# A change to a kernel

A Trainium2 kernel in raw Bass. Each change is traced through the code before it is run; then its result is given, and at the end why.

## The inputs

From the reference program:

~~~python
D_MODEL = 1024
BATCH = 1
SEQ = 256
DEPTH = 2
HEAD_DIM = 64
N_HEADS_A = 16
N_HEADS_B = 16
N_KV_GROUPS_B = 4
HEADS_PER_GROUP = N_HEADS_B // N_KV_GROUPS_B
Q_BLOCK = 128
ROPE_THETA = 500000.0
ROPE_DIM = HEAD_DIM // 4
CMP_BLOCK = 64
SEL_BLOCK = CMP_BLOCK
N_SELECT = 16
WINDOW = 512
SEL_Q_CHUNK = 64
CMP_HIDDEN = 256
N_EXPERTS = 64
TOP_K = 8
D_EXPERT = 256
D_SHARED = 256
ROUTED_SCALE = 2.5
MOE_BLOCK = 256
N_A_LAYERS = DEPTH // 2
N_B_LAYERS = DEPTH - N_A_LAYERS
EPS = 1e-6
FORCE_SCORE = 1e4
kernel_name = 'fox_nsa_yoco_moe_adaln_trunk'
~~~

The reference program's inputs, by name, type and shape:

~~~text
x: float32 [1, 256, 1024]
c: float32 [1, 1024]
positions: int32 [1, 256]
w_ada: float32 [2, 1024, 6144]
b_ada: float32 [2, 6144]
norm_mix: float32 [2, 1024]
norm_ffn: float32 [2, 1024]
w_in_a: float32 [1, 1024, 3088]
b_f_a: float32 [1, 16]
qnorm_a: float32 [1, 64]
knorm_a: float32 [1, 64]
w_o_a: float32 [1, 1024, 1024]
norm_kv: float32 [1024]
w_ada_kv: float32 [1024, 2048]
b_ada_kv: float32 [2048]
w_kv_b: float32 [1024, 1536]
pe_cmp_k: float32 [64, 64]
pe_cmp_v: float32 [64, 64]
w_cmp_k1: float32 [4096, 256]
w_cmp_k2: float32 [256, 64]
w_cmp_v1: float32 [4096, 256]
w_cmp_v2: float32 [256, 64]
knorm_b: float32 [3, 64]
w_in_b: float32 [1, 1024, 1072]
b_gate_b: float32 [1, 48]
qnorm_b: float32 [1, 64]
w_o_b: float32 [1, 1024, 1024]
w_router: float32 [2, 1024, 64]
b_router: float32 [2, 64]
w_exp_gate: float32 [2, 64, 1024, 256]
w_exp_up: float32 [2, 64, 1024, 256]
w_exp_down: float32 [2, 64, 256, 1024]
w_sh_gate: float32 [2, 1024, 256]
w_sh_up: float32 [2, 1024, 256]
w_sh_down: float32 [2, 256, 1024]
~~~

## The kernel

This version passes the check below. Parts that the changes do not touch are left out, as marked.

~~~python
from contextlib import ExitStack
import numpy as np
import concourse.bass as bass
from concourse import mybir
F32 = mybir.dt.float32
I32 = mybir.dt.int32
ALU = mybir.AluOpType
ACT = mybir.ActivationFunctionType
AX = mybir.AxisListType
P = 128
D = 1024
SEQ = 256
NT = SEQ // P
KC = D // P
DH = 64
H = 16
# ... lines 17 to 21 left out
NB = SEQ // CMP
N_EXP = 64
# ... lines 24 to 30 left out
SLOTS = 14
# ... lines 32 to 50 left out
VECTORS = 14
# ... lines 52 to 71 left out
U_EXPERTS = [AT["experts0", 0], AT["experts1", 0]]
# ... lines 73 to 79 left out
class Steps:
    def __init__(self, eng, step):
        self.eng, self.step, self.count = eng, step, {}
    def __call__(self, ins, sem=None):
        sem = sem or self.step
# ... lines 85 to 90 left out
def build(nc, a, out):
    with ExitStack() as ctx:
        def sb(name, shape, dt=F32):
            return ctx.enter_context(nc.sbuf_tensor(name, shape, dt))
        sems = {}
        def sem(name):
            if name not in sems:
                sems[name] = ctx.enter_context(nc.semaphore(name))
            return sems[name]
        PS = ctx.enter_context(nc.psum_tensor("PS", [P, 8, 512], F32))
# ... lines 101 to 103 left out
        uT = sb("uT", [P, KC, SEQ])
        vectors = sb("vectors", [P, VECTORS, KC])
        columns = sb("columns", [P, (VECTORS + 6) * KC])
# ... lines 107 to 111 left out
        ident = sb("ident", [P, P])
        ones = sb("ones", [P, P])
        upto = sb("upto", [P, P])
        before = sb("before", [P, P])
# ... lines 116 to 122 left out
        cos_t = sb("cos_t", [P, NT, ROPE_HALF])
        sin_t = sb("sin_t", [P, NT, ROPE_HALF])
        gain_qa = sb("gain_qa", [P, DH])
# ... lines 126 to 133 stand in the diff
        w_forget = sb("w_forget", [P, KC, H])
        partition_no = sb("partition_no", [P, 1])
# ... lines 136 to 141 stand in the diff
        slot_ranked, weight_ranked = ranked[:, 0], ranked[:, 1]
        capacity = sb("capacity", [N_EXP, 1])
# ... lines 144 to 149 left out
        def cut(at, shape):
            n = int(np.prod(shape))
            v = scratch[:, at:at + n]
            names = " ".join(f"d{i}" for i in range(len(shape)))
            return v if len(shape) == 1 else v.rearrange(f"p ({names}) -> p {names}", **{
                f"d{i}": s for i, s in enumerate(shape)})
        qT = cut(0, [KC, SEQ])
        kT_a = cut(2048, [KC, SEQ])
        forget_keys = cut(4096, [KC, SEQ])
        v_a = cut(6144, [NT, H, DH + 1])
        q_rows = cut(2048, [NT, D])
        kT_b = cut(4096, [2, G, SEQ])
        v_b = cut(6144, [2, NT, G, DH + 1])
        S0 = 9216
# ... lines 164 to 170 left out
        doubled = [cut(S0, [NT, G, 2, DH]), cut(S0 + 1024, [NT, G, 2, DH])]
# ... lines 172 to 182 left out
        v_diag = cut(S0 + 2048, [H, DH])
        cmp_buf = cut(S0, [NT, H * NB])
        cmp_T = cut(S0 + 256, [SEQ])
        visible = cut(S0 + 512, [NT, NB])
        hidden_mask = cut(S0 + 528, [NT, NB])
        uT_flat = uT[:, :, :].rearrange("p k t -> p (k t)")
        pT = uT_flat[:, 4 * SEQ:8 * SEQ]
        F0 = 8224
# ... lines 191 to 197 stand in the diff
            return rows.rearrange("p t (a b c) -> p t a b c", a=2, b=2)[:, :, :, 1, 0:H]
        x_pair = [cut(0, [KC, P]), cut(1024, [KC, P])]
        one_hot = [cut(2048, [NT, P]), cut(2304, [NT, P])]
        hot_w = cut(2560, [NT, P])
        turned_sb = [cut(2816, [512]), cut(S0 + 1184, [512])]
# ... lines 203 to 209 left out
        sh_act = cut(5504, [2, SEQ])
        sh_hid = cut(6016, [2, SEQ])
        scores = cut(6528, [NT, N_EXP])
        chosen_by = cut(6656, [NT, N_EXP])
        replaced = cut(6784, [NT, N_EXP])
        routed = cut(6912, [NT, N_EXP])
        top8 = cut(7168, [NT, 8])
        rsum = cut(7184, [NT])
        w_router = cut(7200, [KC, N_EXP])
# ... lines 219 to 232 left out
        params = sem("params_loaded")
# ... lines 234 to 257 left out
        logits_out, scores_read, scores_shifted = sem("logits_out"), sem("scores_read"), sem("scores_shifted")
# ... lines 259 to 274 left out
            return U_EXPERTS[layer] + GROUP_AT[g] + half * len(GROUPS[g]) + i
        def down_unit(layer, g, i):
# ... lines 277 to 283 stand in the diff
        routing = {n: sem(n) for n in ROUTING_SEMS}
        PER_GROUP = {"onehot_ready": 1, "gathered": 2, "x_ready": 2, "gu_half_out": 1, "gu_out": 1, "gate_ready": 1, "hid_ready": 1,
                     "hot_w_ready": 1, "turned": 1, "turned_copied": 1, "y_out": 2, "y_ready": 2}
# ... lines 287 to 290 left out
        OF_ITEM = {"gathered": ("more_products", 4, 1), "gu": ("more_products", 4, 2), "turned": ("more_products", 4, 3),
# ... lines 292 to 298 left out
        def pe_turn_rows(pe_, src, ready, what, banks_free=()):
# ... lines 300 to 313 left out
        def act_copy_turned(done, dst, what):
            for b in range(KC // 2):
                done.eng.wait_ge(rows_turned, 4 * TURNED.index(what) + b + 1)
                done(done.eng.activation(dst[:, 2 * b:2 * b + 2, :].rearrange("p k t -> p (k t)"),
                                         PS[:, b, :], ACT.Copy), rows_copied)
        def act_modulate(done, what, v):
            done.eng.wait_ge(vectors_ready, 1 + [0, 1, 1, 2, 2][MODULATED.index(what)])
            for b in (0, 2):
                done.eng.wait_ge(rows_turned, 4 * TURNED.index(what) + b + 1)
                for k in (2 * b, 2 * b + 1):
                    done.eng.activation(uT[:, k, :], PS[:, b, (k % 2) * SEQ:(k % 2 + 1) * SEQ], ACT.Identity,
                                        bias=vectors[:, v, k:k + 1], scale=vectors[:, v + 1, k:k + 1]
                                        ).then_inc(modulated_act, 1)
        def dve_modulate(done, what, v):
            for b in (1, 3):
                done.eng.wait_ge(rows_turned, 4 * TURNED.index(what) + b + 1)
                for k in (2 * b, 2 * b + 1):
                    done.eng.tensor_scalar(uT[:, k, :], PS[:, b, (k % 2) * SEQ:(k % 2 + 1) * SEQ],
# ... lines 332 to 337 stand in the diff
            for t in range(NT):
                for k in range(KC):
                    mm = pe_.matmul(PS[:, bank, t * UC:(t + 1) * UC], lhs[:, k, t * P:(t + 1) * P],
# ... lines 341 to 348 left out
        def pe_ada_columns(pe_, j, rows):
            c0 = 2 * (j if j < ADA_FIRST else j - ADA_FIRST if j < ADA_EARLY else j - ADA_EARLY)
            part = ada_acc(j)
            return [pe_.matmul(PS[:, ADA_COLUMNS, c0 + c:c0 + c + 1], part[:, c * P:(c + 1) * P], rows,
# ... lines 353 to 390 left out
        def dve_ada_products(done, j):
            mine = ada_units("vector")
            v = mine.index(j)
            sums = ada_acc(j)
# ... lines 395 to 435 left out
        def pe_attention(pe_, kind, batches, keys, values):
            b0 = BATCHES_FROM[kind]
            def logits(b):
                br, t, g = batches[b]
                w = width(t)
                if b >= 2:
                    pe_.wait_ge(scores_read, b0 + b - 1)
                o = logit_banks(b).rearrange("p (half pair) w -> p half pair w", half=2)
                for i in range(2):
                    pair = 2 * g + i
                    for half in range(2):
                        rows = slice(half * DH, (half + 1) * DH)
                        mm = pe_.matmul(o[:, half, i, 0:w], qT[rows, pair, t * P:(t + 1) * P],
                                        keys(br, pair)[rows, 0:w], start=True, stop=(kind != "fox"))
                    if kind == "fox":
                        for half in range(2):
                            rows = slice(half * DH, (half + 1) * DH)
# ... lines 453 to 487 left out
        def act_attention(done, kind, batches):
# ... lines 489 to 496 left out
            for b, (br, t, g) in enumerate(batches):
                w = width(t)
                eng.wait_ge(scores_shifted, b0 + b + 1)
                for i in range(4):
                    p = softmax_in[b % 3][:, i * w:(i + 1) * w]
                    eng.activation(p, p, ACT.Exp, bias=stats[:, b % 3, 4 + i:5 + i]).then_inc(probs_ready, 1)
# ... lines 503 to 545 left out
        def act_row_norms_by_columns(done, tag, quarters_ready):
# ... lines 547 to 555 left out
            for t in range(NT):
                ins = act.activation(small[:, 68 + t:69 + t], small[:, 64 + t:65 + t], ACT.Sqrt,
                                     bias=small[:, 66 + t:67 + t])
            done(ins, row_roots)
            act_scale_row(act, tag)
        def act_scale_row(act, tag):
            act.wait_ge(row_scales, NORMED.index(tag) + 1)
            act.activation(u[:, 1, :], h[:, 1, :], ACT.Copy, scale=small[:, 71:72]).then_inc(rows_normed, 1)
# ... lines 564 to 570 left out
        def dve_add_rows(done, cols, banks, gate_row, ready=None):
# ... lines 572 to 577 left out
        def act_head_squares(done, tag, i, n, bank, squares=squares):
# ... lines 579 to 585 left out
        def dve_head_norm(done, tag, i, bank, dst, gain_row, ready, squares=squares):
# ... lines 587 to 595 left out
            for t in range(NT):
                done(eng.tensor_tensor(dst[:, t], x[:, 4 * t:4 * t + 4, :],
                                       small[:, 88 + 4 * t:92 + 4 * t].unsqueeze(2).to_broadcast([P, 4, DH]),
                                       ALU.mult))
            for t in range(NT):
                done(eng.tensor_tensor(dst[:, t], dst[:, t], gain_row.unsqueeze(1).to_broadcast([P, 4, DH]),
                                       ALU.mult), ready if t == NT - 1 else None)
        def dve_rope(done, x, n_heads, tmp, ready):
# ... lines 604 to 606 left out
            for t in range(NT):
                x1, x2 = x[:, t, :, 0:ROPE_HALF], x[:, t, :, ROPE_HALF:2 * ROPE_HALF]
                c = cos_t[:, t, :].unsqueeze(1).to_broadcast([P, n_heads, ROPE_HALF])
                s = sin_t[:, t, :].unsqueeze(1).to_broadcast([P, n_heads, ROPE_HALF])
# ... lines 611 to 613 left out
                done(eng.tensor_tensor(td, x1, s, ALU.mult))
                done(eng.tensor_tensor(x1, ta, tb, ALU.subtract))
                done(eng.tensor_tensor(x2, tc, td, ALU.add), ready if t == NT - 1 else None)
# ... lines 617 to 622 stand in the diff
        ranked_ps = PS[:, Y0, 0:2 * NT * N_EXP]
        order_ps = PS[0:1, Y0, 256:256 + N_EXP]
        count_ranked_ps = PS[E64, Y0, 320:321]
        end_ps = PS[E64, Y0 + 1, 0:1]
        n_items_ps = PS[0:1, Y0 + 1, 1:2]
        item_rank_ps = PS[0:1, Y0 + 1, 128:128 + MAX_ITEMS]
        item_base_ps = PS[0:1, Y0 + 1, 192:192 + MAX_ITEMS]
        count_col, rank_col, key_e, n_over, end_col, begin_col, base_col = (e_cols[E64, i:i + 1] for i in range(7))
        def gather_bank(g, half):
            return Y0 + 1 if half and g > 1 else GATHER
        def pe_gather(pe_, hot, chunks, bank=GATHER):
            w = 512 // len(chunks)
            for i, k in enumerate(chunks):
                for t in range(NT):
                    mm = pe_.matmul(PS[:, bank, i * w:(i + 1) * w], u[:, t, k * P:(k + 1) * P],
# ... lines 638 to 655 left out
        def pe_turn(pe_):
            for t in range(NT):
                pe_.transpose(PS[:, GU, 256 + t * P:256 + (t + 1) * P], hot_w[:, t, :], ident[:, :])
            for j in range(2):
                mm = pe_.transpose(PS[:, GU, j * P:(j + 1) * P], h_rows[:, j * P:(j + 1) * P], ident[:, :])
            return mm
        def pe_combine(pe_, hot_wT, rows, half):
            for t in range(NT):
                mm = pe_.matmul(OUT[t][:, half * 512:(half + 1) * 512], hot_wT[0:rows, t * P:(t + 1) * P],
                                y_rows[0:rows, half * 512:(half + 1) * 512], start=False, stop=False,
# ... lines 666 to 672 left out
        def pe_moe(pe_, layer):
            m = moe_sem[layer]
            n_sh = AT[f"shared{layer}", 0]
            tag = f"ffn{layer}"
# ... lines 677 to 688 stand in the diff
                    mm = pe_.matmul(PS[:, 4 + i // 2, (i % 2) * SEQ:(i % 2 + 1) * SEQ],
                                    slot(n_sh + i // 2)[:, k, (i % 2) * P:(i % 2 + 1) * P], uT[:, k, :],
# ... lines 691 to 694 left out
            for t in range(NT):
                for k in range(KC):
                    mm = pe_.transpose(PS[:, 2 * t + k // 4, (k % 4) * P:(k % 4 + 1) * P],
                                       uT[:, k, t * P:(t + 1) * P], ident[:, :])
            mm.then_inc(routing["u_turned"], 1)
            pe_.wait_ge(routing["mask_ready"], layer + 1)
            pe_.matmul(ranks_ps[:, 0, :], before[:, :], routed[:, 0, :], start=True, stop=True).then_inc(m["more_added"], 1)
            pe_.matmul(ranks_ps[:, 1, :], ones[:, :], routed[:, 0, :], start=True, stop=False)
            pe_.matmul(ranks_ps[:, 1, :], before[:, :], routed[:, 1, :], start=False, stop=True)
            for t in range(NT):
                pe_.matmul(counts_ps, ones[:, E64], routed[:, t, :], start=(t == 0), stop=(t == NT - 1))
            for t in range(NT):
                mm = pe_.matmul(count_ps, routed[:, t, :], ones[:, 0:1], start=(t == 0), stop=(t == NT - 1))
            mm.then_inc(routing["ranks_out"], 1)
            pe_.wait_ge(routing["unranked_ready"], layer + 1)
            pe_.wait_ge(routing["shared_act"], layer + 1)
            for kind in range(2):
                for t in range(NT):
                    mm = pe_.transpose(PS[E64, GATHER, (kind * NT + t) * P:(kind * NT + t + 1) * P],
                                       unranked[:, kind, t, :], ident[:, :])
            mm.then_inc(routing["unranked_turned"], 1)
# ... lines 716 to 724 left out
            mm.then_inc(unit_done, 1)
            pe_.wait_ge(*by_group("onehot_ready", layer, 1))
# ... lines 727 to 732 stand in the diff
                    pe_.matmul(ranked_ps[:, c:c + N_EXP], unranked_T[E64, kind, t, :], place[E64, :],
                               start=True, stop=True)
            pe_.matmul(order_ps, partition_no[E64, :], place[E64, :], start=True, stop=True)
            pe_.matmul(count_ranked_ps, place[E64, :], count_col, start=True, stop=True).then_inc(routing["ranked_out"], 1)
            pe_.wait_ge(*by_group("x_ready", layer, 1))
            pe_gather(pe_, one_hot[0], range(4, 8)).then_inc(group_sem["gathered"], 1)
            def item_ends():
                pe_.wait_ge(routing["over_ready"], layer + 1)
                pe_.matmul(end_ps, upto[E64, E64], n_over, start=True, stop=True)
                pe_.matmul(n_items_ps, n_over, ones[E64, 0:1], start=True, stop=True).then_inc(routing["ends_out"], 1)
            def item_tables():
                pe_.wait_ge(routing["items_ready"], layer + 1)
                pe_.matmul(item_rank_ps, partition_no[E64, :], item_of[E64, :], start=True, stop=True)
                pe_.matmul(item_base_ps, base_col, item_of[E64, :], start=True, stop=True).then_inc(routing["items_out"], 1)
# ... lines 747 to 751 left out
            for g, group in enumerate(GROUPS):
# ... lines 753 to 774 left out
                pe_turn(pe_).then_inc(group_sem["turned"], 1)
# ... lines 776 to 805 left out
        def act_moe(done, layer):
            act, m = done.eng, moe_sem[layer]
            tag = f"ffn{layer}"
# ... lines 809 to 816 stand in the diff
            act.wait_ge(routing["u_turned"], layer + 1)
            done(act.activation(u[:, :, :].rearrange("p t d -> p (t d)"), PS[:, 0:4, :].rearrange("p b c -> p (b c)"),
                                ACT.Copy), routing["u_copied"])
            act.wait_ge(routing["unranked_turned"], layer + 1)
            done(act.activation(unranked_T[E64].rearrange("p a t s -> p (a t s)"), PS[E64, GATHER, :], ACT.Copy),
# ... lines 822 to 828 left out
            for g in range(len(GROUPS)):
# ... lines 830 to 835 left out
                act.wait_ge(*by_group("turned", layer, g + 1))
                act.activation(turned_sb[g % 2], PS[:, GU, :], ACT.Copy).then_inc(group_sem["turned_copied"], 1)
            def one_more(i):
# ... lines 839 to 844 left out
                act.wait_ge(*of_item(m, "turned", i))
                act.activation(turned_sb[0], PS[:, GU, :], ACT.Copy).then_inc(m["more_copies"], 1)
            more_items(act, one_more)
        def dve_moe(done, layer):
            dve, m = done.eng, moe_sem[layer]
            tag = f"ffn{layer}"
            dve_row_norms(done, tag)
            dve_modulate(done, tag, OF_LAYER[layer] + SH_F)
# ... lines 853 to 863 stand in the diff
                done(dve.tensor_scalar(unranked[:, 1, t, :], scores[:, t, :], rsum[:, t:t + 1], ROUTED_SCALE,
                                       ALU.mult, ALU.mult))
            dve.wait_ge(routing["ranks_out"], layer + 1)
            done(dve.scalar_tensor_tensor(out=unranked[:, 0], in0=ranks_ps, scalar=1.0, in1=routed,
                                          op0=ALU.add, op1=ALU.mult), routing["unranked_ready"])
            def group_shape(x, n):
                return x.to_broadcast([P, NT, n, P // n])
            def hot(g, slots):
                n = len(GROUPS[g])
                return dve.tensor_tensor(one_hot[g % 2].rearrange("p t (n s) -> p t n s", n=n),
                                         group_shape(iota[:, 1:1 + P // n].unsqueeze(1).unsqueeze(1), n),
                                         group_shape(slots[:, :, GROUPS[g][0]:GROUPS[g][0] + n].unsqueeze(3), n),
                                         ALU.is_equal)
            def hot_weighted(g):
                n = len(GROUPS[g])
                r = GROUPS[g][0]
                return dve.tensor_tensor(hot_w.rearrange("p t (n s) -> p t n s", n=n),
                                         one_hot[g % 2].rearrange("p t (n s) -> p t n s", n=n),
                                         group_shape(weight_ranked[:, :, r:r + n].unsqueeze(3), n), ALU.mult)
# ... lines 883 to 958 left out
        def _(sp):
# ... lines 960 to 975 left out
            def experts(layer):
                m = moe_sem[layer]
                def unit(n, src):
                    at = n - U_EXPERTS[layer] - SLOTS
# ... lines 980 to 983 left out
                    sp.dma_start(ring[:, slot_no(n):slot_no(n) + 1, :], src).then_inc(slot_loaded[slot_no(n)], 16)
# ... lines 985 to 1011 left out
            def used_by(layer, at):
# ... lines 1013 to 1015 left out
                elif at - GROUP_AT[g] < 2 * len(GROUPS[g]):
# ... lines 1017 to 1028 left out
        def _(pool):
            def rows(name_ap):
                return name_ap.partition_broadcast(P)
            done = Steps(pool, pool_step)
            done(pool.memset(eps_col[:, :], EPS))
            done(pool.memset(ones[:, :], 1.0), ones_ready)
# ... lines 1035 to 1042 stand in the diff
                pool.dma_start(bias_router[:, i, :], rows(a["b_router"][i])).then_inc(params, 16)
            for i, name in enumerate(("pe_cmp_k", "pe_cmp_v")):
                for half in range(2):
                    pool.dma_start(pe[half * CMP:(half + 1) * CMP, i, :], a[name]).then_inc(params, 16)
            pool.dma_start(w_forget[:, :, :], a["w_forget"]).then_inc(params, 16)
            pool.dma_start(w_gates[:, :, :], a["w_gates"]).then_inc(params, 16)
            done(pool.memset(ident[:, :], 0.0))
# ... lines 1050 to 1053 left out
            done(pool.affine_select(out=ident[:, :], in_=ident[:, :], compare_op=ALU.not_equal, fill=1.0,
# ... lines 1055 to 1099 left out
            def late_loads(layer):
                pool.wait_ge(mix_added, 4 * layer + 4)
                pool.dma_start(w_router, a["w_router_rows"][layer]).then_inc(router_loaded, 16)
# ... lines 1103 to 1112 left out
            for c, name in enumerate(("w_cmp_k2", "w_cmp_v2")):
# ... lines 1114 to 1121 left out
        def _(pe_):
            pe_.wait_ge(cond_ready, 2)
            pe_.wait_ge(ones_ready, 1)
            pe_ada_first(pe_)
# ... lines 1126 to 1140 stand in the diff
                pe_.matmul(sums[:, 1, :], upto[:, :], lf[:, 1, :], start=False, stop=True).then_inc(sem("cum_out"), 1)
            def forget_rows():
                pe_.wait_ge(sem("cum_ready"), 1)
                for i, rows in enumerate((cum, cum_keys)):
                    for t in range(NT):
                        mm = pe_.transpose(PS[:, 6, i * SEQ + t * P:i * SEQ + (t + 1) * P], rows[:, t, :], ident[:, :])
                mm.then_inc(sem("cum_turned"), 1)
            def turn_unit(j):
# ... lines 1149 to 1151 left out
                src = normed[j % 2].rearrange("p (t c) -> p t c", t=NT)
                for c in range(2):
                    for t in range(NT):
                        mm = pe_.transpose(PS[:, 4 + j % 2, c * SEQ + t * P:c * SEQ + (t + 1) * P],
                                           src[:, t, c * P:(c + 1) * P], ident[:, :])
                mm.then_inc(sem("fox_turned"), 1)
            for j in range(12):
                if j == 11:
                    pe_.wait_ge(sem("fox_v"), 1)
                elif j >= 3:
                    pe_.wait_ge(sem("fox_normed"), j - 2)
                pe_rows_unit(pe_, AT["qkv", j], j % 3, uT)
                pe_ada_parts(pe_, ADA_FIRST + 2 * j)
                if 1 <= j <= 8:
# ... lines 1166 to 1173 stand in the diff
            pe_.wait_ge(sem("fox_v"), 4)
            pe_attention(pe_, "fox", fox_batches, lambda br, pair: kT_a[:, pair, :],
                         lambda br, kt, hd: v_a[:, kt, hd, :])
            pe_turn_rows(pe_, u, (heads_read, 8), "fox_o")
            for j in range(4):
                pe_rows_unit(pe_, AT["out_a", j], 4 + j, uT)
# ... lines 1180 to 1186 left out
            def turn_doubled(i):
# ... lines 1188 to 1190 left out
                for g in range(G):
                    for t in range(NT):
                        mm = pe_.transpose(PS[:, 4 + g // 2, (g % 2) * SEQ + t * P:(g % 2) * SEQ + (t + 1) * P],
# ... lines 1194 to 1208 left out
            def compress(c, j):
                n = AT["cmp", 4 * c + j]
                landed(pe_, n)
                rows = flat[c].rearrange("p m n -> p (m n)")
                for k in range(KC):
                    step = KC * j + k
# ... lines 1215 to 1240 left out
            pe_.transpose(PS[:, 6, 0:G * NB], kc_rows[0:G * NB].rearrange("p a d -> p (a d)"),
                          ident[0:G * NB, 0:G * NB]).then_inc(sem("cmp_k_turned"), 1)
# ... lines 1243 to 1249 left out
            mm.then_inc(sem("cmp_v"), 1)
            pe_turn_rows(pe_, u, normed_rows("mix1"), "mix1",
# ... lines 1252 to 1264 stand in the diff
                for pair in range(H // 2):
                    g = pair // 2
# ... lines 1267 to 1272 left out
            for t in range(NT):
                mm = pe_.transpose(PS[0:H * NB, 7, t * P:(t + 1) * P], cmp_buf[:, t, :], ident[:, :])
# ... lines 1275 to 1293 left out
        def _(act):
            done = Steps(act, act_step)
            act.dma_start(columns[:, :], a["columns"]).then_inc(columns_loaded, 16)
# ... lines 1297 to 1299 left out
            done(act.activation(cond[:, :], columns[:, (VECTORS + 5) * KC:], ACT.Silu), cond_ready)
# ... lines 1301 to 1306 left out
            def copy_unit(j):
                act.wait_ge(sem("fox_turned"), j + 1)
                src = PS[:, 4 + j % 2, :].rearrange("p (c t) -> p c t", c=2)
                if j < 4:
                    done(act.activation(qT[:, 2 * j:2 * j + 2, :], src, ACT.Copy), copied)
                else:
                    done(act.activation(kT_a[:, 2 * j - 8:2 * j - 6, :], src, ACT.Copy), copied)
            for j in range(8):
                act_head_squares(done, "foxn", j, AT["qkv", j], j % 3)
                act_ada_parts(done, ADA_FIRST + 2 * j)
                if j >= 1:
# ... lines 1318 to 1327 stand in the diff
                                    PS[:, (8 + j) % 3, :].rearrange("p (t h d) -> p t h d", t=NT, h=4), ACT.Copy),
                     sem("fox_v"))
# ... lines 1330 to 1332 left out
            act_table(act, ACT.Exp)
            act_attention(done, "fox", fox_batches)
            act_copy_turned(done, uT, "fox_o")
# ... lines 1336 to 1352 left out
            for i in range(4):
# ... lines 1354 to 1356 left out
                src = PS[:, 4:6, :].rearrange("p b (g t) -> p (b g) t", g=2)
                if i >= 2:
                    done(act.activation(kT_b[:, i - 2], src, ACT.Copy), sem("kv_copied"))
                    continue
                for par in range(2):
                    rows = slice(par * DH, (par + 1) * DH)
# ... lines 1363 to 1385 left out
            done(act.activation(small[0:G * NB, 74:75], small[0:G * NB, 73:74], ACT.Sqrt), sem("cmp_k_root"))
            act_table(act, ACT.Silu)
# ... lines 1388 to 1395 stand in the diff
            act_table(act, ACT.Exp)
            act.wait_ge(sem("cmp_shifted"), NT)
            done(act.activation(cmp_buf, cmp_buf, ACT.Exp), sem("cmp_exp"))
            act.wait_ge(sem("cmp_probs_turned"), 1)
            done(act.activation(cmp_T[0:H * NB, :], PS[0:H * NB, 7, 0:SEQ], ACT.Copy), sem("cmp_probsT"))
            act_copy_turned(done, qT, "q_rotated")
            act_attention(done, "nsa", nsa_batches)
            act_copy_turned(done, uT, "nsa_o")
# ... lines 1404 to 1406 left out
        def _(dve):
            done = Steps(dve, dve_step)
            dve.wait_ge(cond_ready, 1)
            dve.tensor_copy(cond_cols, cond[:, :].unsqueeze(2).to_broadcast([P, KC, 32])).then_inc(cond_ready, 1)
# ... lines 1411 to 1413 left out
            dve.wait_ge(params, 16 * N_PARAMS)
            done(dve.tensor_scalar(gain_qa[:, :], gain_qa[:, :], QK_SCALE, None, ALU.mult))
            done(dve.tensor_scalar(gain_qb[:, :], gain_qb[:, :], QK_SCALE, None, ALU.mult))
            done(dve.memset(v_a[:, :, :, DH:DH + 1], 1.0))
# ... lines 1418 to 1446 stand in the diff
                    done(dve.tensor_tensor(forget_keys, PS[:, 6, SEQ:2 * SEQ].unsqueeze(1).to_broadcast([P, KC, SEQ]),
                                           row_of_pair[:, :].unsqueeze(2).to_broadcast([P, KC, SEQ]), ALU.mult),
# ... lines 1449 to 1504 left out
            dve.tensor_copy(cond_cols, cond[:, :].unsqueeze(2).to_broadcast([P, KC, 32])).then_inc(cond_ready, 1)
# ... lines 1506 to 1542 left out
            for par in range(2):
                rows = slice(par * DH, (par + 1) * DH)
                done(dve.tensor_copy(kcz[rows, par, :], PS[rows, 6, 0:G * NB]), sem("kcz_ready"))
            dve.wait_ge(sem("cmp_hidden"), 4)
            for i in range(2):
                done(dve.tensor_copy(hidden_rep[:, i, :].rearrange("p (g i n) -> p g i n", g=G, i=HPG),
                                     hidden[:, i, :].rearrange("p (g n) -> p g n", g=G).unsqueeze(2)
                                     .to_broadcast([P, G, HPG, NB])), sem("cmp_rep"))
            dve.wait_ge(sem("cmp_v"), 1)
            RV = slice(0, H * NB)
            done(dve.tensor_copy(v_cmp_rows[RV, :], PS[RV, 6, P:P + DH]), sem("cmp_v_read"))
            done(dve.tensor_tensor(v_diag[RV], v_cmp_rows[RV, :].unsqueeze(1).to_broadcast([H * NB, H, DH]),
# ... lines 1555 to 1564 stand in the diff
                              gain_qb[:, :], sem("q_normed"))
            for t in range(NT):
                for n in range(NB):
# ... lines 1568 to 1570 left out
                    elif first >= P:
# ... lines 1572 to 1575 left out
            done(dve.tensor_scalar(hidden_mask, visible, -1.0, -MASKED, ALU.add, ALU.mult))
            dve.wait_ge(sem("cmp_logits"), 1)
            for t in range(NT):
                x = cmp_buf[:, t, :].rearrange("p (h n) -> p h n", h=H)
                src = PS[:, 6, t * H * NB:(t + 1) * H * NB].rearrange("p (h n) -> p h n", h=H)
                done(dve.tensor_tensor(x, src, visible[:, t, :].unsqueeze(1).to_broadcast([P, H, NB]), ALU.mult))
                done(dve.tensor_tensor(x, x, hidden_mask[:, t, :].unsqueeze(1).to_broadcast([P, H, NB]), ALU.add))
                done(dve.tensor_reduce(small[:, 32:48], x, AX.X, ALU.max))
                done(dve.tensor_tensor(x, x, small[:, 32:48].unsqueeze(2).to_broadcast([P, H, NB]), ALU.subtract),
# ... lines 1585 to 1603 left out
            def nsa_finish(b, heads, rinv):
# ... lines 1605 to 1609 left out
                done(dve.tensor_tensor(o, o, head_tmp, ALU.add), sem("nsa_o"))
# ... lines 1611 to 1614 left out
_INS = ["x", "c", "positions", "w_ada", "b_ada", "norm_mix", "norm_ffn", "w_in_a", "b_f_a", "qnorm_a", "knorm_a",
# ... lines 1616 to 1618 left out
_UNITS = {"w_in_a": 3 * D, "w_o_a": D, "w_kv_b": 6 * G * DH, "w_in_b": D, "w_o_b": D}
# ... lines 1620 to 1636 left out
    both = np.empty((layers, N_EXP, P, KC, 2, D_EXP), gate.dtype)
# ... lines 1638 to 1642 left out
def kernel(**inputs):
# ... lines 1644 to 1650 left out
    given = {name: _np.asarray(inputs[name]) for name in _INS}
    laid_out = {f"{name}_units": units_of(given[name], n) for name, n in _UNITS.items()}
    w_ada = units_of(given["w_ada"], 6 * D)
    laid_out["w_ada_units"] = _np.concatenate([w_ada[0:24], units_of(given["w_ada_kv"], 2 * D), w_ada[24:48]])
    laid_out["w_cmp_units"] = _np.concatenate([units_of(given["w_cmp_k1"], UC), units_of(given["w_cmp_v1"], UC)])
    laid_out["w_sh_units"] = shared_of(given["w_sh_gate"], given["w_sh_up"], given["w_sh_down"])
    laid_out["w_exp"] = experts_of(given["w_exp_gate"], given["w_exp_up"], given["w_exp_down"])
    laid_out["w_forget"] = rows_of(given["w_in_a"][0, :, 3 * D:])
    laid_out["w_gates"] = rows_of(given["w_in_b"][0, :, D:])
    laid_out["w_router_rows"] = rows_of(given["w_router"])
# ... lines 1661 to 1669 stand in the diff
        args[name] = nc.dram_tensor(f"in_{name}", x.shape, _mybir.dt.from_np(x.dtype), kind="ExternalInput").ap()
    out = nc.dram_tensor("out_0", (1, SEQ, D), _mybir.dt.float32, kind="ExternalOutput").ap()
# ... lines 1672 to 1674 left out
~~~

## The check

Each version is built for the chip and then run in the instruction-level simulator with its race detector on. The run must end, and the outputs must be finite and agree with the reference within bounds. A version can fail by a data race, a semaphore race, a deadlock, NaN or inf, wrong values, a read of memory that it has not written, or a refusal by the build. The simulator fills memory that was never written with NaN and refuses most reads of bytes that still belong to an earlier tile.

## Change 1, to the kernel above

~~~diff
--- before.py
+++ after.py
@@ -126,8 +126,8 @@
         gain_ka = sb("gain_ka", [P, DH])
         gain_qb = sb("gain_qb", [P, DH])
         gain_kb = sb("gain_kb", [P, 3, DH])
-        bias_f = sb("bias_f", [P, H])
-        bias_gate = sb("bias_gate", [P, 3 * H])
+        bias_f = sb("bias_f", [H, 1])
+        bias_gate = sb("bias_gate", [3 * H, 1])
         bias_router = sb("bias_router", [P, 2, N_EXP])
         pe = sb("pe", [P, 2, DH])
         w_gates = sb("w_gates", [P, KC, 3 * H])
@@ -136,6 +136,7 @@
         eps_col = sb("eps_col", [P, 1])
         unused = sb("unused", [P, 1])
         gates = sb("gates", [P, NT, 3 * H])
+        narrow_T = sb("narrow_T", [N_EXP, SEQ])
         small = sb("small", [P, 96])
         stats = sb("stats", [P, 3, 16])
         ranked = sb("ranked", [P, 2, NT, N_EXP])
@@ -191,7 +192,8 @@
         cum = cut(F0, [NT, P])
         cum_keys = cut(F0 + 256, [NT, P])
         forget_queries = cut(F0 + 512, [SEQ])
-        fg = [cut(F0 + 768 + 32 * i, [32]) for i in range(5)]
+        logf_rows = cut(F0 + 768, [NT * H])
+        logits_f, softplus_f = narrow_T[0:H, :], cut(S0 + 2304, [SEQ])[0:H]
         def of_queries(rows):
             return rows.rearrange("p t (a b c) -> p t a b c", a=2, b=2)[:, :, :, 0, 0:H]
         def of_keys(rows):
@@ -277,7 +279,7 @@
             return U_EXPERTS[layer] + GROUP_AT[g] + 2 * len(GROUPS[g]) + i
         def bcast(ap, shape):
             return ap.to_broadcast(shape)
-        ROUTING_SEMS = ["router_out", "scores_ready", "mask_ready", "ranks_out", "unranked_ready", "unranked_turned",
+        ROUTING_SEMS = ["router_out", "sigmoids", "scores_ready", "mask_ready", "ranks_out", "scores_read", "unranked_ready", "unranked_turned",
                         "unranked_copied", "place_ready", "ranked_out", "order_ready", "over_ready", "ends_out",
                         "items_ready", "items_out", "tables_ready", "shared_act", "shared_hid",
                         "u_turned", "u_copied"]
@@ -332,6 +334,16 @@
                                            vectors[:, v + 1, k:k + 1], vectors[:, v, k:k + 1], ALU.mult, ALU.add
                                            ).then_inc(modulated_dve, 1)
         KV_BANK = [0, 1, 2, 0, 1, 6]
+        def pe_narrow(pe_, w, bank, lhs, columns, turned):
+            for k in range(KC):
+                mm = pe_.matmul(PS[0:columns, bank, 0:SEQ], w[:, k, :], lhs[:, k, :], start=(k == 0), stop=(k == KC - 1))
+            mm.then_inc(turned, 1)
+        def narrow_rows(bank, at, columns):
+            return PS[:, bank, at:at + NT * columns].rearrange("p (t c) -> p t c", t=NT)
+        def pe_narrow_rows(pe_, src, rows):
+            for t in range(NT):
+                mm = pe_.transpose(rows[:, t, :], src[:, t * P:(t + 1) * P], ident[0:src.shape[0], 0:src.shape[0]])
+            return mm
         def pe_rows_unit(pe_, n, bank, lhs):
             landed(pe_, n)
             w = slot(n)
@@ -617,6 +629,7 @@
         OUT = [PS[:, 0:2, :].rearrange("p b c -> p (b c)"), PS[:, 2:4, :].rearrange("p b c -> p (b c)")]
         GATHER, GU, Y0 = 4, 5, 6
         E64 = slice(0, N_EXP)
+        scores_ps = narrow_rows(Y0, SEQ, N_EXP)
         ranks_ps = PS[:, Y0 + 1, 0:NT * N_EXP].rearrange("p (t e) -> p t e", t=NT)
         counts_ps = PS[E64, Y0 + 1, 128:128 + N_EXP]
         count_ps = PS[E64, Y0 + 1, 192:193]
@@ -677,12 +690,10 @@
             pe_turn_rows(pe_, u, normed_rows(tag), tag)
             pe_modulated(pe_, tag)
             pe_.wait_ge(router_loaded, 16 * (layer + 1))
-            for t in range(NT):
-                for k in range(KC):
-                    mm = pe_.matmul(PS[:, Y0, t * N_EXP:(t + 1) * N_EXP], uT[:, k, t * P:(t + 1) * P],
-                                    w_router[:, k, :], start=(k == 0), stop=(k == KC - 1))
-            mm.then_inc(routing["router_out"], 1)
+            pe_narrow(pe_, w_router, Y0, uT, N_EXP, routing["router_out"])
             pe_gate(pe_, 2 * layer + 1)
+            pe_.wait_ge(routing["sigmoids"], layer + 1)
+            pe_narrow_rows(pe_, narrow_T[E64, :], scores_ps).then_inc(routing["scores_ready"], 1)
             for i in range(4):
                 landed(pe_, n_sh + i // 2)
                 for k in range(KC):
@@ -727,6 +738,7 @@
             pe_.wait_ge(routing["unranked_copied"], layer + 1)
             pe_gather(pe_, one_hot[0], range(0, 4)).then_inc(group_sem["gathered"], 1)
             pe_.wait_ge(routing["place_ready"], layer + 1)
+            pe_.wait_ge(routing["scores_read"], layer + 1)
             for kind in range(2):
                 for t in range(NT):
                     c = (kind * NT + t) * N_EXP
@@ -809,8 +821,7 @@
             act_row_norms_by_columns(done, tag, (mix_added, 4 * layer))
             act_modulate(done, tag, OF_LAYER[layer] + SH_F)
             act.wait_ge(routing["router_out"], layer + 1)
-            done(act.activation(scores.rearrange("p t e -> p (t e)"), PS[:, Y0, 0:NT * N_EXP], ACT.Sigmoid),
-                 routing["scores_ready"])
+            done(act.activation(narrow_T[E64, :], PS[E64, Y0, 0:SEQ], ACT.Sigmoid), routing["sigmoids"])
             act_gate(done, 2 * layer + 1)
             act.wait_ge(unit_done, AT[f"shared{layer}", 0] + 1)
             done(act.activation(sh_act.rearrange("p j t -> p (j t)"), PS[:, 4, :], ACT.Silu), routing["shared_act"])
@@ -853,11 +864,11 @@
             dve_gate_diag(done, 2 * layer + 1)
             dve.wait_ge(routing["scores_ready"], layer + 1)
             for t in range(NT):
-                done(dve.tensor_tensor(chosen_by[:, t, :], scores[:, t, :], bias_router[:, layer, :], ALU.add))
+                done(dve.tensor_tensor(chosen_by[:, t, :], scores_ps[:, t, :], bias_router[:, layer, :], ALU.add))
                 done(dve.max(top8[:, t, :], chosen_by[:, t, :]))
                 done(dve.match_replace(replaced[:, t, :], top8[:, t, :], chosen_by[:, t, :], MASKED))
             done(dve.tensor_tensor(routed, replaced, chosen_by, ALU.not_equal), routing["mask_ready"])
-            done(dve.tensor_tensor(scores, scores, routed, ALU.mult))
+            done(dve.tensor_tensor(scores, scores_ps, routed, ALU.mult), routing["scores_read"])
             done(dve.tensor_reduce(rsum, scores, AX.X, ALU.add))
             done(dve.reciprocal(rsum, rsum))
             for t in range(NT):
@@ -1035,8 +1046,10 @@
             pool.dma_start(pos_i[:, :], a["positions"].rearrange("o (t p) -> p (o t)", p=P),
                            allow_slow_non_contiguous=True).then_inc(params, 16)
             for dst, src in ((gain_qa, "qnorm_a"), (gain_ka, "knorm_a"), (gain_qb, "qnorm_b"),
-                             (bias_f, "b_f_a"), (bias_gate, "b_gate_b")):
+                             ):
                 pool.dma_start(dst[:, :], rows(a[src][0])).then_inc(params, 16)
+            for dst, src in ((bias_f, "b_f_column"), (bias_gate, "b_gate_column")):
+                pool.dma_start(dst[:, :], a[src]).then_inc(params, 16)
             for i in range(3):
                 pool.dma_start(gain_kb[:, i, :], rows(a["knorm_b"][i])).then_inc(params, 16)
             for i in range(2):
@@ -1126,15 +1139,14 @@
             pe_turn_rows(pe_, u, normed_rows("mix0"), "mix0")
             pe_modulated(pe_, "mix0")
             pe_.wait_ge(params, 16 * N_PARAMS)
-            for t in range(NT):
-                for k in range(KC):
-                    mm = pe_.matmul(PS[:, 6, t * H:(t + 1) * H], uT[:, k, t * P:(t + 1) * P], w_forget[:, k, :],
-                                    start=(k == 0), stop=(k == KC - 1))
-            mm.then_inc(sem("forget_out"), 1)
+            pe_narrow(pe_, w_forget, 6, uT, H, sem("forget_out"))
+            def forget_turn():
+                pe_.wait_ge(sem("logf_ready"), 1)
+                pe_narrow_rows(pe_, logits_f, narrow_rows(6, SEQ, H)).then_inc(sem("logf_turned"), 1)
             def forget_sums():
-                lf = fg[4].rearrange("p (t h) -> p t h", t=NT)
-                sums = PS[:, 6, 2 * H:4 * H].rearrange("p (t h) -> p t h", t=NT)
-                pe_.wait_ge(sem("logf_ready"), 1)
+                lf = logf_rows.rearrange("p (t h) -> p t h", t=NT)
+                sums = narrow_rows(6, SEQ + NT * H, H)
+                pe_.wait_ge(sem("logf_copied"), 1)
                 pe_.wait_ge(consts, 1)
                 pe_.matmul(sums[:, 0, :], upto[:, :], lf[:, 0, :], start=True, stop=True)
                 pe_.matmul(sums[:, 1, :], ones[:, :], lf[:, 0, :], start=True, stop=False)
@@ -1166,8 +1178,10 @@
                     turn_unit(j - 1)
                 pe_ada_pair(pe_, ADA_FIRST + 2 * j)
                 if j == 2:
+                    forget_turn()
+                elif j == 3:
                     forget_sums()
-                elif j == 3:
+                elif j == 4:
                     forget_rows()
             pe_.wait_ge(sem("forget_rows_ready"), 1)
             pe_.wait_ge(sem("fox_copied"), 8)
@@ -1252,13 +1266,12 @@
                          [(sem("kv_doubled"), 4), (sem("kv_values"), 2), (sem("kcz_ready"), 2)])
             pe_modulated(pe_, "mix1")
             pe_.wait_ge(sem("cmp_v_read"), 1)
-            for t in range(NT):
-                for k in range(KC):
-                    mm = pe_.matmul(PS[:, 6, t * 3 * H:(t + 1) * 3 * H], uT[:, k, t * P:(t + 1) * P],
-                                    w_gates[:, k, :], start=(k == 0), stop=(k == KC - 1))
-            mm.then_inc(sem("gates_out"), 1)
+            pe_narrow(pe_, w_gates, 6, uT, 3 * H, sem("gates_out"))
             for j in range(4):
                 pe_rows_unit(pe_, AT["q", j], j, uT)
+                if j == 0:
+                    pe_.wait_ge(sem("gates_active"), 1)
+                    pe_narrow_rows(pe_, narrow_T[0:3 * H, :], narrow_rows(6, SEQ, 3 * H)).then_inc(sem("gates_turned"), 1)
             pe_turn_rows(pe_, q_rows, (sem("q_normed"), 4), "q")
             pe_.wait_ge(sem("gates_ready"), 1)
             for t in range(NT):
@@ -1318,10 +1331,10 @@
                     copy_unit(j - 1)
                 if j == 0:
                     act.wait_ge(sem("forget_abs"), 1)
-                    done(act.activation(fg[2], fg[1], ACT.Exp, scale=-1.0), sem("forget_exp"))
+                    done(act.activation(softplus_f, softplus_f, ACT.Exp, scale=-1.0), sem("forget_exp"))
                 elif j == 1:
                     act.wait_ge(sem("forget_1p"), 1)
-                    done(act.activation(fg[3], fg[2], ACT.Ln), sem("forget_ln"))
+                    done(act.activation(softplus_f, softplus_f, ACT.Ln), sem("forget_ln"))
             for j in range(4):
                 act.wait_ge(unit_done, AT["qkv", 8 + j] + 1)
                 done(act.activation(v_a[:, :, 4 * j:4 * j + 4, 0:DH],
@@ -1388,8 +1401,9 @@
             compressed(1)
             hidden_of(1)
             act_modulate(done, "mix1", OF_LAYER[1] + SH_M)
-            act.wait_ge(sem("gates_biased"), 1)
-            done(act.activation(gates[:, :, :], gates[:, :, :], ACT.Sigmoid), sem("gates_ready"))
+            act.wait_ge(sem("gates_out"), 1)
+            done(act.activation(narrow_T[0:3 * H, :], PS[0:3 * H, 6, 0:SEQ], ACT.Sigmoid, bias=bias_gate[:, :]),
+                 sem("gates_active"))
             for j in range(4):
                 act_head_squares(done, "qn", j, AT["q", j], j)
             act_copy_turned(done, qT, "q")
@@ -1418,29 +1432,28 @@
             done(dve.memset(cut(F0, [512]), 0.0))
             done(dve.memset(of_keys(cum), 1.0))
             done(dve.memset(of_queries(cum_keys), 1.0))
-            z, az, ez, lnz, logf = fg
             def forget_gate(step):
                 if step == 0:
                     dve.wait_ge(sem("forget_out"), 1)
-                    done(dve.tensor_tensor(z.rearrange("p (t h) -> p t h", t=NT),
-                                           PS[:, 6, 0:2 * H].rearrange("p (t h) -> p t h", t=NT),
-                                           bias_f[:, :].unsqueeze(1).to_broadcast([P, NT, H]), ALU.add))
-                    done(dve.tensor_scalar(az, z, -1.0, None, ALU.mult))
-                    done(dve.tensor_tensor(az, az, z, ALU.max), sem("forget_abs"))
+                    done(dve.tensor_scalar(logits_f, PS[0:H, 6, 0:SEQ], bias_f[:, :], None, ALU.add))
+                    done(dve.scalar_tensor_tensor(out=softplus_f, in0=logits_f, scalar=-1.0, in1=logits_f,
+                                                  op0=ALU.mult, op1=ALU.max), sem("forget_abs"))
                 elif step == 1:
                     dve.wait_ge(sem("forget_exp"), 1)
-                    done(dve.tensor_scalar(ez, ez, 1.0, None, ALU.add), sem("forget_1p"))
-                    done(dve.tensor_scalar(z, z, 0.0, None, ALU.min))
+                    done(dve.tensor_scalar(softplus_f, softplus_f, 1.0, None, ALU.add), sem("forget_1p"))
                 elif step == 2:
                     dve.wait_ge(sem("forget_ln"), 1)
-                    done(dve.tensor_tensor(logf, z, lnz, ALU.subtract), sem("logf_ready"))
+                    done(dve.scalar_tensor_tensor(out=logits_f, in0=logits_f, scalar=0.0, in1=softplus_f,
+                                                  op0=ALU.min, op1=ALU.subtract), sem("logf_ready"))
                 elif step == 3:
+                    dve.wait_ge(sem("logf_turned"), 1)
+                    done(dve.tensor_copy(logf_rows, PS[:, 6, SEQ:SEQ + NT * H]), sem("logf_copied"))
+                elif step == 4:
                     dve.wait_ge(sem("cum_out"), 1)
-                    sums = PS[:, 6, 2 * H:4 * H].rearrange("p (t h) -> p t h", t=NT
-                                                           ).unsqueeze(2).to_broadcast([P, NT, 2, H])
+                    sums = narrow_rows(6, SEQ + NT * H, H).unsqueeze(2).to_broadcast([P, NT, 2, H])
                     done(dve.tensor_copy(of_queries(cum), sums))
                     done(dve.tensor_scalar(of_keys(cum_keys), sums, -1.0, None, ALU.mult), sem("cum_ready"))
-                elif step == 4:
+                elif step == 5:
                     dve.wait_ge(sem("cum_turned"), 1)
                     dve.wait_ge(consts, 1)
                     done(dve.tensor_copy(forget_queries, PS[:, 6, 0:SEQ]))
@@ -1555,10 +1568,8 @@
                                    block_diag[:, :].unsqueeze(2).to_broadcast([H * NB, H, DH]), ALU.mult))
             dve_vectors(done, 8, 14, [(OF_LAYER[1] + SC_M, 3), (OF_LAYER[1] + SC_F, 4)])
             dve_modulate(done, "mix1", OF_LAYER[1] + SH_M)
-            dve.wait_ge(sem("gates_out"), 1)
-            done(dve.tensor_tensor(gates[:, :, :], PS[:, 6, 0:NT * 3 * H].rearrange("p (t c) -> p t c", t=NT),
-                                   bias_gate[:, :].unsqueeze(1).to_broadcast([P, NT, 3 * H]), ALU.add),
-                 sem("gates_biased"))
+            dve.wait_ge(sem("gates_turned"), 1)
+            done(dve.tensor_copy(gates[:, :, :], narrow_rows(6, SEQ, 3 * H)), sem("gates_ready"))
             for j in range(4):
                 dve_head_norm(done, "qn", j, j,
                               q_rows[:, :, j * UC:(j + 1) * UC].rearrange("p t (h d) -> p t h d", h=4),
@@ -1661,9 +1672,11 @@
     laid_out["columns"] = columns_of(given["b_ada"][0], given["b_ada_kv"], given["b_ada"][1], given["norm_mix"][0],
                                      given["norm_ffn"][0], given["norm_kv"], given["norm_mix"][1],
                                      given["norm_ffn"][1], given["c"])
-    for name in ("x", "positions", "b_f_a", "qnorm_a", "knorm_a", "pe_cmp_k", "pe_cmp_v", "w_cmp_k2", "w_cmp_v2",
-                 "knorm_b", "b_gate_b", "qnorm_b", "b_router"):
+    for name in ("x", "positions", "qnorm_a", "knorm_a", "pe_cmp_k", "pe_cmp_v", "w_cmp_k2", "w_cmp_v2",
+                 "knorm_b", "qnorm_b", "b_router"):
         laid_out[name] = given[name]
+    laid_out["b_f_column"] = given["b_f_a"].reshape(H, 1)
+    laid_out["b_gate_column"] = given["b_gate_b"].reshape(3 * H, 1)
     for name, value in laid_out.items():
         x = _np.ascontiguousarray(value)
         arrays[f"in_{name}"] = x
~~~

### Trace

1. Hunks in order.
- `bias_f` becomes [16,1] and `bias_gate` [48,1]; new SBUF tensor `narrow_T` [64,256].
- `fg` is removed. `logf_rows` is at F0+768, `logits_f` is `narrow_T[0:16]`, and `softplus_f` is at S0+2304, 256 wide, 16 rows.
- `ROUTING_SEMS` gains "sigmoids" and "scores_read".
- New helpers `pe_narrow`, `narrow_rows`, `pe_narrow_rows`.
- `scores_ps` is bank Y0=6, columns 256:384.
- The router becomes a transposed product, then sigmoid, then transposes; `scores_ready` moves to PE.
- PE waits on `routing["scores_read"]` before the ranked products.
- ACT sigmoid goes to `narrow_T`. DVE reads `scores_ps`, and its second read increments `scores_read`.
- The bias loads become column loads.
- The forget path moves to bank 6 rows 0:16, with steps 0 to 5 and new semaphores `logf_turned`, `logf_copied`.
- The gates path uses bank 6 and new semaphores `gates_active`, `gates_turned`; `gates_biased` is gone.
- The host arrays gain `b_f_column`, `b_gate_column`.

2. Does the params count still match? Before, five loads came from the tuple loop. Now three come from it and two from the new loop, each adding 16. The total is unchanged. The host lays out (16,1) and (48,1), which match the tiles.

3. Forget products. `pe_narrow` writes PS[0:16,6,0:256] with lhsT [128,16] and rhs [128,256]: legal and within one bank. DVE adds `bias_f[:, :]` as a [16,1] scalar after its own params wait. `softplus_f` = max(-z,z), then exp(-x), +1, ln. Last, min(z,0) - softplus gives log sigmoid. Each scalar_tensor_tensor has its SBUF inputs starting at partition 0, one quadrant. The values are right.

4. Can the forget chain block? At PE j=2, `forget_turn` waits `logf_ready`, DVE step 2, which needs `forget_ln` from ACT j=1, which needs `fox_turned` 1 from PE j=1. At j=3 `forget_sums` waits `logf_copied`, which needs `logf_turned` from j=2. At j=4 `forget_rows` waits `cum_ready`, DVE step 4, after `cum_out` from j=3. No wait points forward in PE order, provided the DVE loop (left out) calls steps 0 to 5 by j.

5. Bank 6 columns. Logits are at 0:256, log f at 256:288, sums at 288:320, then turned rows at 0:512 after `cum_ready`. The accumulation in sums[:,1] has its start on the `ones` product, and the `upto` product follows immediately, so no bits are cleared between them. DVE copies 256:288 before PE's sums, through `logf_copied`. Whether S0+2304 is otherwise live then is in lines left out.

6. Gates. `pe_narrow` gives 48 rows. ACT waits `gates_out` and applies sigmoid with bias [48,1]; PE waited for params earlier, so the bias has landed by then. PE waits `gates_active`, and two transposes fill 256:352. DVE waits `gates_turned`, copies, and increments `gates_ready`. PE waits that before the compressed logits reuse bank 6. The last reader of `narrow_T` before this is PE's router transposes of layer 0, which precede `gates_out` in PE order.

7. Router in layer 0. PE writes PS[0:64,6,0:256]; ACT waits `router_out` and writes `narrow_T[E64]`. PE waits `sigmoids` and transposes [64,128] with a 64x64 identity into 256:384. DVE reads `scores_ps` with one PSUM input and one SBUF input, which is legal. The Trainium skill's PSUM page allows VectorE at most one PSUM tensor input, and both new reads keep to it.

8. Is the second read of `scores_ps` finished before PE writes bank 6 again? PE first waits `unranked_ready`, which DVE raises after `done(dve.tensor_tensor(scores, scores_ps, routed, ALU.mult), ...)` and its dependants. That holds whatever `scores_read` does.

9. What is `routing["scores_read"]`? It is made by `routing = {n: sem(n) for n in ROUTING_SEMS}`, and `sem` makes a new semaphore only `if name not in sems`; otherwise it returns the cached object. Above it the code has `logits_out, scores_read, scores_shifted = sem("logits_out"), sem("scores_read"), sem("scores_shifted")`. The name is already taken, so attention and routing share one semaphore. "sigmoids" shows no such clash in the printed lines.

10. Effect in MoE. At layer 0 the PE wait is for 1. The fox batches have already raised the semaphore past it, because PE's fox waits reach `b0 + b - 1`. The wait is vacuous, and step 8 covers the access.

11. Effect in the NSA attention, which runs after ffn0. Let F be the number of fox batches, so b0=F. The semaphore holds F+1 on entry: F from fox and 1 from ffn0's DVE multiply. PE's guard is `if b >= 2: pe_.wait_ge(scores_read, b0 + b - 1)`.
- b=2 needs F+1, already met with no NSA batch read. The intent was that batch 0 be read.
- b=3 needs F+2, met after batch 0 only; the intent was batches 0 and 1.
- A middle b: met after b-2 reads, so batch b-2 may still be unread. The last b is the same.

The guard implies that batch b takes batch b-2's logit banks, so PE may write them while DVE reads them.

12. Does another wait order it? If PE turned batch b-2's probabilities before issuing logits(b), `probs_ready` would imply the read. The order of logits and turns is in left-out lines. However, `softmax_in[b % 3]` and `stats[:, b % 3, ...]` keep three batches in flight, and the guard exists for logits issued ahead. For b=2 with logits issued two ahead, nothing printed makes PE wait for DVE's read of batch 0.

13. Does this count as a semaphore race instead? The ffn increment comes from DVE, and the attention increments evidently do as well, given the name and `scores_shifted`. They would then be ordered in one queue. A given value is always reached by the same increment, so the count is simply one too high. The unordered pair is the matmul write against the DVE read in one bank and quadrant, which the PSUM page names as a collision.

14. Weighing. Arithmetic, shapes, PSUM columns and the new waits of the forget and gate paths close. The finding is the reused name "scores_read", which leaves every NSA guard one short from batch 2 on. A hang is unlikely, since an extra increment only releases waits early. The forecast is a data race on the logit banks in the second layer's attention; the remaining doubt is the hidden issue order inside `pe_attention`.

Verdict before the run: it fails with a data race (chance of passing: 10 in 100).

### Result

The version failed with a data race.

~~~text
PsumBankConflict: PSUM bank conflict (core 0): DVE READ(PS) and the earlier PE WRITE(PS) both use PSUM bank 0, partitions 0-31, and nothing orders them: the earlier instruction is PE instruction #2736 and engine DVE is only synchronized with PE instructions through #2729.
Prior Instruction I-7518 :  PE Matmult out=[dt.float32@PS_set+256:[[4096, 128], [1, 128]]] in=[dt.float32@scratch_set+4608:[[12288, 64], [1, 128]], dt.float32@scratch_set+1280:[[12288, 64], [1, 128]]] start_tensor_calc=True stop_tensor_calc=True tile_size=(64, 128) tile_position=(0, 0) 
Current Instruction I-12728 : DVE TensorTensor wait:S[logits_out]>=9 out=[dt.float32@scratch_set+9216:[[12288, 128], [1, 512]]] in=[dt.float32@PS_set:[[4096, 128], [256, 4], [1, 128]], dt.float32@causal_set+128:[[256, 128], [0, 4], [1, 128]]] op=AluOpType.add  update:S[scores_read]++1
~~~

## Trying a fix

Steps 9 and 11 found this fault. The DVE read waiting for `logits_out` 9 is the first NSA batch, so F is 8; PE #2736 writes bank 0 after `scores_read` reached 9 through the routing increment. Routing needs its own semaphore name.

~~~diff
--- before.py
+++ after.py
@@ -280,5 +280,5 @@
         def bcast(ap, shape):
             return ap.to_broadcast(shape)
-        ROUTING_SEMS = ["router_out", "sigmoids", "scores_ready", "mask_ready", "ranks_out", "scores_read", "unranked_ready", "unranked_turned",
+        ROUTING_SEMS = ["router_out", "sigmoids", "scores_ready", "mask_ready", "ranks_out", "router_scores_read", "unranked_ready", "unranked_turned",
                         "unranked_copied", "place_ready", "ranked_out", "order_ready", "over_ready", "ends_out",
                         "items_ready", "items_out", "tables_ready", "shared_act", "shared_hid",
@@ -739,5 +739,5 @@
             pe_gather(pe_, one_hot[0], range(0, 4)).then_inc(group_sem["gathered"], 1)
             pe_.wait_ge(routing["place_ready"], layer + 1)
-            pe_.wait_ge(routing["scores_read"], layer + 1)
+            pe_.wait_ge(routing["router_scores_read"], layer + 1)
             for kind in range(2):
                 for t in range(NT):
@@ -869,5 +869,5 @@
                 done(dve.match_replace(replaced[:, t, :], top8[:, t, :], chosen_by[:, t, :], MASKED))
             done(dve.tensor_tensor(routed, replaced, chosen_by, ALU.not_equal), routing["mask_ready"])
-            done(dve.tensor_tensor(scores, scores_ps, routed, ALU.mult), routing["scores_read"])
+            done(dve.tensor_tensor(scores, scores_ps, routed, ALU.mult), routing["router_scores_read"])
             done(dve.tensor_reduce(rsum, scores, AX.X, ALU.add))
             done(dve.reciprocal(rsum, rsum))
~~~

With the routing increment on its own semaphore, `scores_read` counts only attention batches again, and the NSA guard at b=2 waits for the first batch's read. The new name is raised once per layer and waited for at `layer + 1`, so it cannot block. One more semaphore is needed, which could exceed the supply. A second fault in the second layer, hidden by the early stop, remains possible but less likely than a pass. Chance of passing: 86 in 100.

The patched version passed the check.

The run confirms that a separate counter closes the fault, that one more semaphore fits, and that no second fault shows in the simulator; the patched version was not run on a chip. The patch cures the fault and gives up no overlap or part of the change. Dropping the routing wait and its increment would likely also serve, since step 8 finds the read ordered by `unranked_ready`; no run tested that.

## Why change 1 failed

`routing = {n: sem(n) for n in ROUTING_SEMS}` goes through `sem`, which returns the cached object for a known name, so a wait for a count accepts any increment of that name. Before the change attention alone raised this counter, and the guard in `pe_attention` counted its reads exactly. The bank rule is on the Trainium skill's PSUM page. A chip could be harmed, by a collision or by logits overwritten before they are read; not run.

The trace in hindsight. The cause was reached. Steps 9 and 11 decided it, and they hold.

Step 12 rested on the left-out order of logits and turns in `pe_attention`; the message settles that nothing orders the pair. Step 13 took the attention increments to be DVE's from the name; the message's `update:S[scores_read]++1` confirms it. Step 4 assumed the left-out calls of `forget_gate`, and step 5 left open whether S0+2304 was live. The patched version keeps both parts, so in the simulator neither is a fault.

To carry over. When a change adds a semaphore through a helper that caches by name, search the whole kernel for that name, and if it exists recount every wait on it with the new increments included.
